# A change to a kernel

A Trainium2 kernel in Tile. Each change is traced through the code before it is run; then its result is given, and at the end why.

## The inputs

From the reference program:

~~~python
D_MODEL = 1024
BATCH = 1
SEQ = 512
DEPTH = 2
HEAD_DIM = 64
ROPE_THETA = 10000.0
NORM_EPS = 1e-6
BLOCK = 128
A_HEADS = 6
IDX_HEADS = 8
IDX_DIM = 64
TOPK_MAX = 256
B_GROUPS = ((128, 1), (512, 4), (2048, 16))
B_HEADS_PER_GROUP = 4
B_HEADS = B_HEADS_PER_GROUP * len(B_GROUPS)
C_HEADS = 8
C_KV_HEADS = 2
C_WINDOW = 128
N_BRANCHES = 3
D_FF = 4 * D_MODEL
IN_WIDTHS = (A_HEADS * HEAD_DIM, HEAD_DIM, HEAD_DIM,
             IDX_HEADS * IDX_DIM, IDX_DIM, IDX_HEADS,
             B_HEADS * HEAD_DIM, B_HEADS * HEAD_DIM, B_HEADS * HEAD_DIM,
             C_HEADS * HEAD_DIM, C_KV_HEADS * HEAD_DIM, C_KV_HEADS * HEAD_DIM,
             N_BRANCHES * D_MODEL)
IN_WIDTH = sum(IN_WIDTHS)
SB_HEADS = 4
MLA_HEADS = 4
RWKV_HEADS = 8
SB_WIDTH = SB_HEADS * HEAD_DIM
MLA_WIDTH = MLA_HEADS * HEAD_DIM
RWKV_WIDTH = RWKV_HEADS * HEAD_DIM
MIX_WIDTH = SB_WIDTH + MLA_WIDTH + RWKV_WIDTH
MLA_Q_LORA = 192
MLA_KV_LORA = 128
MLA_NOPE_DIM = 64
MLA_ROPE_DIM = 32
def setup_inputs(seed=0):
    out = dict(first_inputs(seed))
    for name, value in second_inputs(seed + 1).items():
        if name != "x":
            out[name + "_2"] = value
    return out
def setup_inputs(seed=0):
    import zlib
    import numpy as np
    out = dict(_drawn_inputs(seed))
    spreads = {}
    factors = {'idx_k_norm': 3.262,
     'sinks': 8.0,
     'mla_q_norm_2': 8.0,
     'mla_kv_norm_2': 8.0,
     'rwkv_w2_2': 3.809,
     'rwkv_a0_2': 6.695,
     'rwkv_gn_g_2': 8.0,
     'rwkv_gn_b_2': 8.0,
     'ffn_conv_b_2': 8.0}
    for name, (base, spread) in spreads.items():
        noise = np.random.default_rng([zlib.crc32(name.encode()), seed]).standard_normal(out[name].shape)
        drawn = base * np.exp(spread * noise) if base else spread * noise
        out[name] = __import__('jax').numpy.asarray(drawn.astype(out[name].dtype))
    for name, factor in factors.items():
        out[name] = (out[name] * factor).astype(out[name].dtype)
    return out
~~~

## The kernel

This version passes the check below. Parts that the changes do not touch are left out, as marked.

~~~python
import numpy as np
from contextlib import ExitStack
import concourse.bass as bass
import concourse.tile as tile
from concourse import mybir
F32 = mybir.dt.float32
F32R = mybir.dt.float32r
I32 = mybir.dt.int32
AF = mybir.ActivationFunctionType
OP = mybir.AluOpType
AX = mybir.AxisListType
S = 512
D = 1024
NT = S // 128
# ... lines 15 to 90 left out
    at = {"wa": rw + 1536 + N, "gd": rw + 1664 + N, "m0": 768 + N, "m2": 960 + N,
          "m1": np.concatenate([896 + np.arange(64), 1088 + np.arange(32), np.full(32, -1)])}
# ... lines 93 to 111 left out
        self.at, self.parts, self.n = {}, [], 0
    def add(self, name, v):
        v = np.asarray(v, np.float32).reshape(-1, 128)
        self.at[name] = (self.n, v.shape[0])
# ... lines 116 to 152 left out
def layout(ins):
# ... lines 154 to 193 left out
    ct = np.cos(ang).astype(f)
# ... lines 195 to 210 left out
class Clock:
# ... lines 212 to 220 left out
    def keys(ap):
        ap = plain(ap)
        pitch = max(ap.ap[0][0], 1)
        lo = ap.offset % pitch
        hi = lo
        for st, n in list(ap.ap)[1:]:
            d = st * (n - 1)
            lo, hi = lo + min(d, 0), hi + max(d, 0)
        return [(ap.tensor.name, q) for q in range(max(lo * 4 // pitch, 0), min(hi * 4 // pitch, 3) + 1)]
    def ready(self, ap):
        return max(self.w.get(n, (0.0, None))[0] for n in self.keys(ap))
    def done(self, ap):
        return max(x.get((ap.tensor.name, q), (0.0, None))[0] for q in range(4) for x in (self.w, self.r))
# ... lines 234 to 265 left out
        two = op in ("tensor_scalar", "tensor_copy") and not psum
# ... lines 267 to 273 left out
        more = self.TO_PE if e == "tensor" else 0.0
        ki, ko = [n for x in ins for n in self.keys(x)], [n for x in outs for n in self.keys(x)]
        for n, at in [(n, self.w) for n in ki + ko] + [(n, self.r) for n in ko]:
# ... lines 277 to 296 left out
class Flow:
# ... lines 298 to 301 left out
    def keep(self, n):
        self.kept += n - self.cur.kept
        self.cur.kept = n
# ... lines 305 to 307 left out
    def urgent(self, gen):
        self.urgents.append(Task(gen))
# ... lines 310 to 345 left out
    def until(self, cond, when=None):
        ck = self.clock
        while True:
# ... lines 349 to 354 left out
            if cond():
                nxt.append(when())
# ... lines 357 to 359 left out
class Stream:
    LOADS, PARTS, AHEAD, EXTRA = 4, 3, 3, 1
    def __init__(self, K, tiles):
        self.K, self.tiles = K, tiles
# ... lines 364 to 373 left out
    def splitter(self):
        K = self.K
        nc, ck = K.nc, K.clock
        while self.ns < len(self.tiles):
# ... lines 378 to 385 left out
            t = self.st.pop(self.ns)
            while ck.ready(t) > K.flow.now:
                yield "at", ck.ready(t)
            if own:
# ... lines 390 to 393 left out
                self.ring.append(self.ns)
# ... lines 395 to 397 left out
            for H, L, x in parts:
                nc.scalar.activation(H, x, AF.Copy)
# ... lines 400 to 402 left out
            self.parts[self.ns] = [(H, L) for H, L, _ in parts]
# ... lines 404 to 406 left out
            if sums and sums[0] is not None:
                scr = K.ch(name="scr", shape=(128, 2, 128))
                for k in range(4):
                    nc.scalar.activation(scr, t.rearrange("p (o k c) -> p k o c", o=2, k=4)[:, k], AF.Copy,
# ... lines 411 to 414 left out
    def next(self):
        if self.k == 8:
            self.K.flow.until(lambda: self.nu in self.parts,
                              lambda: max(self.K.clock.ready(p[1]) for p in self.parts[self.nu]))
            self.cur = self.parts.pop(self.nu)
# ... lines 420 to 423 left out
        s = slice(i * 128, (i + 1) * 128)
# ... lines 425 to 432 left out
class Held(list):
    def __init__(self, ws, n):
        self.ws, self.n = ws, n
    def __getitem__(self, k):
        while len(self) <= k:
            self.append(self.ws.next())
            self.last = self.ws.nu - 1
        return list.__getitem__(self, k)
HALF = slice(0, 256), slice(256, 512)
ROT = [(i + 16) % 32 for i in range(32)]
class Chunk:
    def __init__(self, ap, slot, arena):
        self.ap, self.slot, self.arena = ap, slot, arena
        self.tensor = ap.tensor
        arena.clock.start_at(ap, arena.since[slot])
    def __del__(self):
        self.arena.since[self.slot] = self.arena.clock.done(self.ap)
        self.arena.free.append(self.slot)
# ... lines 451 to 454 left out
    def rearrange(self, *a, **k):
        return self.ap.rearrange(*a, **k)
def slot(xs, i):
    return lambda v: xs.__setitem__(i, v)
def full(xs):
    return all(x is not None for x in xs)
def plain(x):
    return x.ap if isinstance(x, Chunk) else x
class Arena:
# ... lines 464 to 470 left out
    def take(self, shape, dt, name):
        slot = min(self.free, key=lambda i: self.since[i])
        self.free.remove(slot)
        return Chunk(self.pool.tile(list(shape), dt, name=name, tag=f"{self.name}{slot}", bufs=1), slot, self)
# ... lines 475 to 490 left out
class Kern:
    SPARE = 14
    NX = 3
    RK = 0, 0, 0, 0, 0
# ... lines 495 to 500 stand in the diff
    EX = 3, 3, 4
    def __init__(self, tc, A, at, out, dbg=None, stop=None):
        self.clock = Clock()
        self.tc, self.nc, self.A, self.at, self.out = tc, Engines(tc.nc, self.clock), A, at, out
        self.dbg, self.stop = dbg or {}, stop
        self.flow = Flow(self.clock)
        self.label = None
    def ch(self, dt=F32, name="c", shape=(128, 512)):
        f = self.flow
        if f.cur is not None and f.cur.kept:
            f.keep(f.cur.kept - 1)
        return self.free.take(shape, dt, name)
    def need(self, n):
        f = self.flow
        while f.cur.kept < n:
            if len(self.free) - f.kept >= n - f.cur.kept:
                f.keep(n)
            else:
                yield None
    def room(self, n):
        self.flow.until(lambda: len(self.free) - self.flow.kept >= n)
    def bank(self, shape=(128, 512)):
# ... lines 523 to 526 left out
    def take(self, shape=(128, 512)):
        while len(self.pfree) < 2 or self.pfree.when() > self.flow.now + 0.3:
            yield None
        return self._bank(shape)
    def sm(self, n, name, bufs=4, dt=F32):
        return self.sp.tile([128, n], dt, name=name, tag=f"s{n}_{name}", bufs=bufs)
# ... lines 533 to 546 left out
    def split(self, x, scale=None):
        nc = self.nc
        H, L = self.ch(F32R, "h"), self.ch(F32R, "l")
        if scale is None:
            nc.scalar.activation(H, x, AF.Copy)
# ... lines 552 to 556 left out
    def split_g(self, x, put, scale=None):
# ... lines 558 to 560 left out
        if scale is None:
            nc.scalar.activation(H, x, AF.Copy)
# ... lines 563 to 568 left out
        put((H, L))
        yield 0.6
    def block(self, xs, w=None, half=None, pt=None):
        nc, flow = self.nc, self.flow
# ... lines 573 to 575 left out
        c = slice(0, S) if half is None else HALF[half]
# ... lines 577 to 591 left out
    def pair(self, xs):
        nc, flow = self.nc, self.flow
        ws = [self.ws.hold(8) for _ in range(2)]
        pts = [self.bank() for _ in range(2)]
# ... lines 596 to 608 left out
    def blocks_n(self, xs, halves, n):
        if not halves:
            for _ in range(n):
# ... lines 612 to 615 left out
        for i in range(n):
            ws.append(self.ws.hold(8))
            pts.append(self.block(xs, ws[i], 0))
        while pts:
            w = ws.pop(0)
            yield self.block(xs, w, 1, pts.pop(0))
# ... lines 622 to 626 left out
    def norm_chunk(self, x, j, first=False):
# ... lines 628 to 631 left out
        yield from self.split_g(x, slot(xs, j), self.col(self.ngain, j))
# ... lines 633 to 642 left out
    def col_sums(self, ps, lhs, rhs, n):
        for i in range(NT):
            self.nc.tensor.matmul(ps[:, i, :n], lhs[:, i * 128:(i + 1) * 128], rhs, start=True, stop=True)
    def bcast(self, nat):
# ... lines 647 to 668 left out
        ps = yield from self.take((128, 4, 1))
# ... lines 670 to 684 left out
    def setup(self, es):
# ... lines 686 to 690 left out
        self.sp = es.enter_context(tc.tile_pool(name="sp", bufs=2))
# ... lines 692 to 719 left out
        self.ident, self.ones = cst[:, :128], cst[:, 128:]
# ... lines 721 to 729 left out
    def rope_tables(self):
# ... lines 731 to 742 left out
        c2 = float(np.float32(np.floor((2 * np.pi - c1) * 2 ** 20) / 2 ** 20))
# ... lines 744 to 760 left out
    def rope_g(self, pt, T, put, scale=None):
# ... lines 762 to 785 left out
    def transposed(self, x):
        pt = yield from self.take((128, 4, 128))
        for i in range(NT):
            self.nc.tensor.transpose(pt[:, i, :], x[:, i * 128:(i + 1) * 128], self.ident)
        yield 0.5
        return pt
    def values_g(self, pt, put, n=128):
# ... lines 793 to 801 left out
        tr = yield from self.transposed(x)
# ... lines 803 to 841 left out
        ps = []
# ... lines 843 to 870 left out
        on = self.ch(name="on")
# ... lines 872 to 886 left out
        pt = yield from self.take((128, 4, 128))
# ... lines 888 to 901 left out
    def workers(self, jobs, n, rank=1):
        q = list(jobs)
        def work():
            while q:
                yield from q.pop(0)
                self.flow.keep(0)
        for _ in range(n):
            self.flow.add(work(), rank)
# ... lines 910 to 977 left out
    def jobs_a(self, aq, K, masks, OT, done):
        jobs = []
# ... lines 980 to 989 left out
    def jobs_c(self, cq, B, M, nsnk, snk, l, OT, done):
        jobs = []
# ... lines 992 to 1005 left out
    def dilated_values(self, pt, g, put):
# ... lines 1007 to 1011 left out
        nc.vector.tensor_tensor(x, pt, self.rstdB, op=OP.mult)
        del pt
        yield 0.6
        tr = yield from self.take((128, 4, 128))
# ... lines 1016 to 1028 left out
        runs = [(0, (0, 1)), (1, (2, 3))] if g == 0 else [(0, (0, 1, 2, 3))]
# ... lines 1030 to 1055 left out
        for s, at in sc:
# ... lines 1057 to 1083 left out
        for p, at in pts:
# ... lines 1085 to 1107 left out
    def dilated_out(self, B, OT, done):
# ... lines 1109 to 1113 left out
        ps = yield from self.take((128, 4, 128))
# ... lines 1115 to 1121 left out
        ps = yield from self.take((128, 4, 16))
# ... lines 1123 to 1125 left out
        nat = self.sp.tile([128, 4, 2, 2, 4], F32, name="dnat", bufs=1)
# ... lines 1127 to 1147 left out
        ps = yield from self.take((128, 4, 128))
# ... lines 1149 to 1154 left out
        ps = yield from self.take((128, 4, 8))
# ... lines 1156 to 1197 left out
        nc.scalar.activation(x, pt, AF.Identity, bias=0.0, scale=self.col(f"idx{l}"))
# ... lines 1199 to 1236 left out
    def first_layer(self, l):
        nc, A, flow = self.nc, self.A, self.flow
# ... lines 1239 to 1251 left out
        two = self.pair(xs) if l == 0 else [self.block(xs)]
# ... lines 1253 to 1269 left out
        def b_part(sp):
            for g in range(3):
                for n in "qkv":
                    self.room(4)
                    pt = self.block(xs)
                    put = lambda t, n=n, g=g: Bd.__setitem__((n, sp, g), t)
# ... lines 1276 to 1308 left out
        def branch(b, OT, done, ndone):
            gs = [None] * 8
            for j in range(8):
# ... lines 1312 to 1316 left out
                if b < 2:
                    flow.urgent(gated_g(self.block(OT), gs, j, b))
            if b == 2:
                flow.until(lambda: len(done) == ndone)
                OT = self.all_parts(OT)
                for j in range(8):
                    flow.urgent(gated_g(self.block(OT), gs, j, b))
        b_part(0)
        cq, B = [None] * 4, {}
        for j in range(4):
            self.room(8)
            flow.urgent(self.rope_g(self.block(xs), T, slot(cq, j)))
        flow.urgent(self.rope_g(self.block(xs), T, lambda t, B=B: B.__setitem__("ck", t)))
        flow.urgent(self.values_g(self.block(xs), lambda t, B=B: B.__setitem__("vc", t)))
        nc.vector.tensor_scalar(nsnk, snk, -1.0, None, op0=OP.mult)
        OTc, dc = [], []
        self.workers(self.jobs_c(cq, B, M, nsnk, snk, l, OTc, dc), 2)
# ... lines 1334 to 1353 left out
        for j in range(8):
            flow.urgent(res_g(self.block(m), j, f"h{l}a"))
        del m, gated_g
        xs = self.nxs
        flow.urgent(self.norm_rstd(square=True))
        acc = [None] * 8
        def up_g(pt, put):
# ... lines 1361 to 1367 left out
            yield from self.split_g(r, put)
        def acc_g(pt, j):
            yield from self.need(1)
            a = self.ch(name="pacc")
            nc.scalar.activation(a, pt, AF.Copy)
# ... lines 1373 to 1384 left out
        for half in range(2):
            hid = [None] * 16
            for f in range(16):
                flow.urgent(up_g(self.block(xs), slot(hid, f)))
# ... lines 1389 to 1392 left out
            for j in range(8):
                pt = self.block(hid)
                flow.urgent(acc_g(pt, j) if half == 0 else down_g(pt, j))
# ... lines 1396 to 1402 left out
    def between(self):
        nc, A, flow = self.nc, self.A, self.flow
        self.xs = self.nxs
        flow.urgent(self.norm_rstd())
        self.two = self.kp.tile([128, 2], F32, name="two")
# ... lines 1408 to 1420 left out
    def scaled(self, pt, p=slice(0, 128), scale=1.0):
# ... lines 1422 to 1427 left out
    def spill(self):
# ... lines 1429 to 1432 left out
        while x:
# ... lines 1434 to 1436 left out
            self.side.dma_start(self.xd[8 - len(x)], x.pop(0))
    def fill(self):
        self.x = []
        for j in range(8):
            x = self.ch(name="x")
            self.side.dma_start(x, self.xd[j])
            self.x.append(x)
# ... lines 1444 to 1447 left out
    def shifted_g(self, pt, mu, put, norm):
        nc = self.nc
        if norm:
            c = yield from self.scaled(pt)
            del pt
            yield 0.6
            yield from self.need(1)
            p = self.ch(name="tp")
        else:
            yield from self.need(2)
            c, p = self.ch(name="tc"), self.ch(name="tp")
            nc.scalar.activation(c, pt, AF.Copy)
            del pt
            yield 0.5
        nc.scalar.activation(p[:, :1], c[:, :1], AF.Copy, scale=-1.0)
        nc.gpsimd.tensor_tensor(p[:, 1:], c[:, :S - 1], c[:, 1:], op=OP.subtract)
        yield 1.2
        yield 0.6
# ... lines 1466 to 1471 stand in the diff
        self.xs = None
        R = {"k": [None] * 4, "r": [None] * 4, "v": [None] * 4}
        lora = [self.ch(name="lora") for _ in range(2)]
# ... lines 1475 to 1478 left out
        mu = lambda i: self.col(f"mu{l}", i)
# ... lines 1480 to 1489 left out
        flow.add(self.rwkv_prep(l, R), self.RK[0])
        flow.add(self.rwkv_inverse(R), self.RK[1])
        for _ in range(2):
            flow.add(self.rwkv_pairs(R), self.RK[2])
        flow.add(self.rwkv_state(l, R), self.RK[3])
        flow.add(self.rwkv_out(l, R, OTr, dr), self.RK[4])
        four = self.blocks_n(xs, l > 0, self.NA[0])
        for i, n in enumerate(ORDER):
            pt = next(four) if i < self.NA[0] else self.block(xs)
            j = int(n[1]) if n[1].isdigit() else 0
            if n[0] == "m":
                flow.urgent(self.mla_block(l, pt, j, mc))
            elif n[0] == "s":
                flow.urgent(self.sb_block(pt, j, sbx, l == 0))
            elif n == "wa":
                flow.urgent(self.shifted_g(pt, mu(0), put_wa, l == 0))
# ... lines 1506 to 1512 stand in the diff
                    pass
            if n == self.MLA:
# ... lines 1515 to 1518 left out
        self.sb(l, sbx, OTs, ds, lambda: len(dm) == NT and "KR" in R)
        del sbx, mc
        flow.until(lambda: len(dm) == len(ds) == NT)
# ... lines 1522 to 1533 left out
        def rest_g(pt, j, h):
# ... lines 1535 to 1540 left out
            while h not in ln["pm"]:
                yield None
            nc.vector.tensor_tensor(x[:, c], x[:, c], ln["pm"][h][:, :256], op=OP.subtract)
# ... lines 1544 to 1556 left out
            if ln["c"][h] == 8:
                del ln["pm"][h]
            yield 0.4
        def mean_g(h, o):
            while "wB" not in R:
# ... lines 1562 to 1568 left out
                nc.vector.tensor_scalar(wB, w[:, 4, :, None].to_broadcast([128, 4, 128]), 1.0 / D, None, op0=OP.mult)
# ... lines 1570 to 1573 left out
            pm = yield from self.take()
            for m in range(4):
                nc.tensor.matmul(pm[:, :256], R["wB"][:, m, :], o[m][:, c], start=(m == 0), stop=False)
            while not all(first):
                yield None
            nc.tensor.matmul(pm[:, :256], self.mean, self.lacc[:, c], start=False, stop=True)
            self.ln["pm"][h] = pm
            del pm
            yield 0.5
        for j in range(8):
            flow.urgent(part_g(self.block(o), j))
# ... lines 1585 to 1588 left out
        for h in range(2):
            flow.until(lambda: len(dr) >= 2 * h + 2)
            if h == 0:
                self.room(8)
                o = [(self.ch(F32R, "h"), self.ch(F32R, "l"), [False, False]) for _ in range(4)]
            for m in range(4):
                self.split_half(OTr[m], o[m], h)
            flow.urgent(mean_g(h, list(OTr)))
# ... lines 1597 to 1600 left out
            for j in range(8):
                if h == 0:
                    ws.append(self.ws.hold(4))
                flow.urgent(rest_g(self.block(o, ws[j], h), j, h))
# ... lines 1605 to 1607 left out
            flow.urgent(self.lnorm_g(h))
        del o, ws, OTr, OTs, OTm, R
        def act_g(pt, f, put):
# ... lines 1611 to 1620 left out
            put(c)
            yield 0.5
        def gate_g(pt, c, put):
            while not c:
                yield None
            t = c.pop()
# ... lines 1627 to 1629 left out
            yield from self.split_g(t, put)
# ... lines 1631 to 1633 left out
        for f in range(22):
            c = []
            flow.urgent(act_g(next(four) if f < self.NA[1] // 2 else self.block(xs), f, c.append))
            flow.urgent(gate_g(next(four) if f < self.NA[1] // 2 else self.block(xs), c, slot(hid, f)))
            if f == self.NA[1] // 2 - 1:
                for _ in four:
# ... lines 1640 to 1642 left out
        def res_g(pt, j, h=None):
            c = slice(0, S) if h is None else HALF[h]
# ... lines 1645 to 1651 left out
        for j in range(6):
            flow.urgent(res_g(self.block(hid), j))
        self.ws.extra = self.EX[2]
        w = {}
        for h in range(2):
            for j in (6, 7):
                if h == 0:
                    w[j] = self.ws.hold(22)
                flow.urgent(res_g(self.block(hid, w[j], h), j, h))
# ... lines 1661 to 1672 left out
    def lsum(self, j, h):
        nc, ln = self.nc, self.ln
        hs = (0, 1) if h is None else (h,)
        if h is None and (ln["n"][0] > 0) == (ln["n"][1] > 0):
            hs = (None,)
# ... lines 1678 to 1691 left out
    def center_g(self, h):
# ... lines 1693 to 1696 left out
        pm = yield from self.take()
# ... lines 1698 to 1724 left out
        ps = yield from self.take((128, 2, 1))
# ... lines 1726 to 1779 left out
    def mla_block(self, l, pt, a, mc):
        nc = self.nc
        p = slice(0, 64 if a == 1 else 128)
# ... lines 1783 to 1790 left out
        if a == 1:
            kr = mc["kr"] = self.ch(name="kr")
            nc.scalar.activation(kr[64:96], pt[64:96], AF.Copy)
        mc["sq", a], mc["cg", a] = sq, cg
        yield 1.0
    def mla(self, l, mc, OT, done):
        nc, A, flow = self.nc, self.A, self.flow
        T, Q, K, V = {}, {}, {}, []
# ... lines 1799 to 1803 left out
        def prep():
# ... lines 1805 to 1813 left out
            for i in range(NT):
                t = slice(i * 128, (i + 1) * 128)
# ... lines 1816 to 1827 left out
            q = [self.ch(name="mq") for _ in range(4)]
            for m in range(3):
# ... lines 1830 to 1833 left out
                if m < 2:
                    nc.scalar.activation(q[2 * m][:64], pt[:64], AF.Copy)
                    nc.scalar.activation(q[2 * m + 1][:64], pt[64:], AF.Copy)
                    del pt
                    yield 1.0
                else:
                    ro = []
                    yield from self.rope_g(pt, T, ro.append)
                    del pt
                    yield 0.1
                    for h in range(4):
                        nc.scalar.activation(q[h][64:96], ro[0][32 * h:32 * h + 32], AF.Copy)
# ... lines 1846 to 1851 left out
            nc.scalar.activation(rB, pb, AF.Copy)
            del pb, uqA, uqB, ro, q
            yield 0.5
            k = [self.ch(name="mk") for _ in range(4)]
# ... lines 1856 to 1864 left out
            r = slice(64, 96)
# ... lines 1866 to 1875 left out
            for a in range(2):
# ... lines 1877 to 1882 left out
                nc.vector.tensor_tensor(v, pt, rs[:, 1, 2 * a:2 * a + 2, None].to_broadcast([128, 2, 256]), op=OP.mult)
                del pt
                V.append(v)
                yield 0.6
        del C, Sn
        flow.urgent(prep())
        jobs = []
        for i in range(NT):
            def make(h, i=i):
                n = (i + 1) * 128
# ... lines 1893 to 1899 stand in the diff
            t = yield from self.scaled(pt, scale=0.125 if n < 2 else 1.0)
            yield from self.need(1)
        else:
            yield from self.need(2)
            t = self.ch(name="sbx")
            nc.scalar.activation(t, pt, AF.Copy, scale=0.125 if n < 2 else 1.0)
        del pt
        yield 0.5
        if n >= 4:
            yield 0.1
            tr = yield from self.transposed(t)
            t = self.ch(name="sbv", shape=(128, 4, 128))
            nc.scalar.activation(t, tr, AF.Copy)
            del tr
            yield 0.5
        qkv[n // 2][n % 2] = t
    def sb(self, l, qkv, OT, done, gate):
        q, k, v = qkv
        past = self.const(512, 256)
# ... lines 1919 to 1925 stand in the diff
        n = (i + 1) * 128
        dg = slice(n - 128, n)
        def job(h):
# ... lines 1929 to 1931 left out
                yield None
            if st["o"] is None:
# ... lines 1934 to 1940 stand in the diff
            w, kp = self.ch(name="w"), self.ch(name="kp")
            nc.scalar.activation(kp[:, :n], ps[:, :n], AF.Sigmoid, scale=-1.0)
# ... lines 1943 to 1948 left out
            nc.vector.tensor_tensor_scan(cum[:, n - 2::-1], kp[:, n - 1:0:-1], self.zeros(n - 1), 1.0,
                                         op0=OP.mult, op1=OP.add)
# ... lines 1951 to 1956 stand in the diff
                nc.tensor.transpose(pt[:, a * 128:(a + 1) * 128], w[:, a * 128:(a + 1) * 128], self.ident)
            yield n / 1200.0
            yield from self.need(1)
            p = self.ch(name="pT")
            nc.scalar.activation(p[:, :n], pt[:, :n], AF.Copy)
# ... lines 1962 to 1970 left out
            if st["n"] == 4:
                yield from self.out_tile(st, 4, OT, i)
                done.append(i)
        return [job(h) for h in range(4)]
    def rwkv_prep(self, l, R):
        nc = self.nc
        K = INV_SQRT_E_HALF
# ... lines 1978 to 1987 left out
        def decay(j):
            yield from self.need(5)
            lora, wa = R["lora"], R["wa"]
            cj = slice(j * 128, (j + 1) * 128)
            pw = yield from self.take()
            nc.tensor.matmul(pw, lora[0][:64, cj], wa[:64], start=True, stop=True)
            yield 0.9
            u, cs = self.ch(name="u"), self.ch(name="cs")
            nc.scalar.activation(u, pw, AF.Tanh, bias=hw[:, j:j + 1], scale=0.5)
            del pw
            yield 0.5
            nc.vector.tensor_scalar(u, u, 1.0, None, op0=OP.add)
            for c in range(NT):
                t = slice(c * 128, (c + 1) * 128)
                nc.vector.tensor_tensor_scan(cs[:, t], u[:, t], self.zeros(128), 0.0, op0=OP.add, op1=OP.add)
            pa = yield from self.take()
            nc.tensor.matmul(pa, lora[0][64:, cj], wa[64:], start=True, stop=True)
            yield 0.9
            a = ag[j] = self.ch(name="a")
            nc.scalar.activation(a, pa, AF.Tanh, bias=ha[:, j:j + 1], scale=0.5)
            del pa, lora, wa
            bm = self.sp.tile([128, 2, 4], F32, name="bm", bufs=4)
            nc.vector.tensor_scalar(bm[:, 0], cs[:, 63::128], K, None, op0=OP.mult)
            nc.vector.tensor_scalar(bm[:, 1], cs[:, 63::128], -K, None, op0=OP.mult)
            yield 0.5
            E2, E3 = self.ch(name="E2"), self.ch(name="E3")
            nc.vector.tensor_scalar(a, a, 0.5, 0.5, op0=OP.mult, op1=OP.add)
            for c in range(NT):
                t = slice(c * 128, (c + 1) * 128)
                nc.scalar.activation(E2[:, t], cs[:, t], AF.Exp, bias=bm[:, 0, c:c + 1], scale=-K)
                nc.scalar.activation(E3[:, t], cs[:, t], AF.Exp, bias=bm[:, 1, c:c + 1], scale=K)
                if c == 1:
                    yield 0.6
            nc.scalar.activation(ep[:, j], bm[:, 0], AF.Exp)
            nc.scalar.activation(em[:, j], bm[:, 1], AF.Exp)
            e2[j], e3[j] = E2, E3
# ... lines 2024 to 2030 stand in the diff
                yield None
            yield from self.need(1)
            if pn is None:
                pn = yield from self.take((128, 4, 8))
# ... lines 2035 to 2037 left out
            self.col_sums(pn[:, :, 2 * j:2 * j + 2], q, self.two, 2)
            yield 1.0
        n2 = self.sp.tile([128, 4, 8], F32, name="n2", bufs=2)
        nc.vector.tensor_scalar(n2, pn, 1e-12, None, op0=OP.max)
        del pn, q
# ... lines 2043 to 2045 left out
        for i in range(NT):
            nc.tensor.transpose(pr[:8, i * 128:(i + 1) * 128], rn[:, i, :], self.ident)
# ... lines 2048 to 2051 left out
        nc.scalar.activation(rT[:8], pr[:8], AF.Copy)
# ... lines 2053 to 2055 left out
        R.pop("wa")
        R["lora"][0] = None
        f = self.sp.tile([128, 4, 4], F32, name="fdec", bufs=2)
        for j in range(4):
            nc.vector.tensor_tensor(f[:, j, :3], e2[j][:, 127:511:128], em[:, j, 1:], op=OP.mult)
# ... lines 2061 to 2075 stand in the diff
            R["k"][j] = R["r"][j] = ag[j] = None
            kk, t = self.ch(name="kk"), self.ch(name="t")
            nc.vector.tensor_scalar(t, a, -1.0, self.col(f"k_a{l}", j), op0=OP.add, op1=OP.mult)
            yield 0.9
            nc.vector.scalar_tensor_tensor(kk, k, self.col(f"k_k{l}", j), rb, op0=OP.mult, op1=OP.mult)
            del rb
            nc.vector.scalar_tensor_tensor(k, t, 1.0, k, op0=OP.add, op1=OP.mult)
            yield 1.0
            nc.gpsimd.tensor_tensor(a, kk, a, op=OP.mult)
            nc.vector.scalar_tensor_tensor(t, r, self.col(f"r_k{l}", j), k, op0=OP.mult, op1=OP.mult)
            E2, E3 = e2[j], e3[j]
            e2[j] = e3[j] = None
            for c2 in range(2):
                s = slice(c2 * 256, c2 * 256 + 256)
                KR[j][c2] = self.ch(name="KR", shape=(128, 2, 2, 128))
                kv, ev = kk[:, s].rearrange("p (c t) -> p c t", c=2), E2[:, s].rearrange("p (c t) -> p c t", c=2)
                nc.vector.tensor_tensor(KR[j][c2][:, :, 0, 1:], kv[:, :, 1:], ev[:, :, :127], op=OP.mult)
# ... lines 2093 to 2100 stand in the diff
                s = slice(c2 * 256, c2 * 256 + 256)
                nc.vector.tensor_tensor(KR[j][c2][:, :, 1, :], r[:, s].rearrange("p (c t) -> p c t", c=2),
# ... lines 2103 to 2119 stand in the diff
        Dm = [self.ch(name="D", shape=(128, 16, 32)) for _ in range(2)]
        def gather(c, g):
            for qd in range(4):
                p = slice(32 * qd, 32 * qd + 32)
                for hf in range(2):
                    a0 = 32 * qd + 16 * hf
                    u0 = 8 * c + 4 * g
                    nc.scalar.activation(Dm[hf][p, :, u0:u0 + 4].rearrange("p t u -> p u t"),
                                         AT[c][g][p, :, a0:a0 + 16], AF.Copy)
                if qd == 1:
                    yield 0.6
        last = None
        for c in range(NT):
# ... lines 2133 to 2139 stand in the diff
                nc.vector.tensor_tensor(t, ps, msk[:, None, :128].to_broadcast([128, 4, 128]), op=OP.mult)
                del ps, t
# ... lines 2142 to 2147 left out
        Du = [self.ch(name="Du", shape=(128, 16, 32)) for _ in range(2)]
        X = [self.ch(name="X", shape=(128, 16, 32)) for _ in range(2)]
# ... lines 2150 to 2156 left out
        tmp = [self.ch(name="tmp") for _ in range(2)]
        for jc in range(31):
# ... lines 2159 to 2161 left out
            for hf in range(2):
# ... lines 2163 to 2167 left out
                nc.vector.tensor_tensor(tv, Du[hf][:, lo:, jc:jc + 1].to_broadcast([128, m, w]),
                                        row[:, None, :].to_broadcast([128, m, w]), op=OP.mult)
                todo.append((X[hf][:, lo:, :w], tv))
# ... lines 2171 to 2179 left out
        def expand(c, g):
# ... lines 2181 to 2184 left out
            for qd in range(4):
                p = slice(32 * qd, 32 * qd + 32)
                for hf in range(2):
                    a0 = 32 * qd + 16 * hf
                    u0 = 8 * c + 4 * g
                    nc.scalar.activation(tt[p, :, a0:a0 + 16],
                                         Du[hf][p, :, u0:u0 + 4].rearrange("p t u -> p u t"), AF.Copy)
# ... lines 2192 to 2194 left out
            for lev in range(2):
                px = yield from self.take((128, 4, 128))
                for j in range(4):
                    nc.tensor.transpose(px[:, j, :], tt[:, j, :], self.ident)
                yield from self.need(2)
                xn, ab = self.ch(name="xn", shape=(128, 4, 128)), self.ch(name="ab", shape=(128, 4, 128))
                nc.gpsimd.tensor_tensor(ab, AT[c][g].ap, low[:, None, lev * 128:lev * 128 + 128]
                                        .to_broadcast([128, 4, 128]), op=OP.mult)
                yield 0.5
                nc.scalar.activation(xn, px, AF.Copy)
                del px
# ... lines 2206 to 2211 left out
                nc.scalar.activation(un, pu, AF.Copy)
# ... lines 2213 to 2223 left out
        self.workers([expand(c, g) for c in range(NT) for g in range(2)], self.NX, self.RK[1])
    def rwkv_pairs(self, R):
        nc = self.nc
        bf = [slice(0, 64), slice(64, 128)]
        while "Du" not in R or not full(R["v"]):
            yield None
        while R.setdefault("pc", 0) < NT:
            c = R["pc"]
# ... lines 2232 to 2272 stand in the diff
        Ms = None
        while "KR" not in R:
# ... lines 2275 to 2277 left out
        KR = R["KR"]
        for c in range(NT):
# ... lines 2280 to 2286 stand in the diff
                if c:
                    nc.tensor.matmul(px[:, 2 * j:2 * j + 2, :], KR[j][c // 2][:, c % 2, 0, :], Ms[:, j, :],
# ... lines 2289 to 2295 stand in the diff
            xn = self.ch(name="xn", shape=(128, 8, 64))
            nc.scalar.activation(xn, px, AF.Copy, scale=-1.0)
            del px
            yield 0.5
            pS = yield from self.take()
            for h in range(8):
                nc.tensor.matmul(pS[:, hs[h]], R["TT", c, h % 2][:, h // 2, :], xn[:, h, :], start=True, stop=True)
            yield 1.7
            yield from self.need(1)
            sa = self.ch(name="sa")
            nc.scalar.activation(sa, pS, AF.Copy)
            del pS, xn
            yield 0.5
            if c + 1 < NT:
                pm = yield from self.take((128, 4, 128))
# ... lines 2311 to 2317 stand in the diff
                if c:
                    nc.tensor.matmul(py[:, 2 * j:2 * j + 2, :], KR[j][c // 2][:, c % 2, 1, :], Ms[:, j, :],
# ... lines 2320 to 2328 stand in the diff
                yield from self.need(3)
                fb, Mn = self.ch(name="fb", shape=(128, 4, 128)), self.ch(name="Ms", shape=(128, 4, 128))
                nc.gpsimd.tensor_tensor(fb, blk[:, None, :128].to_broadcast([128, 4, 128]),
                                        R["f"][:, :, c:c + 1].to_broadcast([128, 4, 128]), op=OP.mult)
                if c:
                    nc.vector.tensor_tensor(Mn, Ms.ap, pm, op=OP.add)
                    nc.vector.tensor_tensor(Mn, Mn, fb, op=OP.mult)
                else:
                    nc.vector.tensor_tensor(Mn, pm, fb, op=OP.mult)
                Ms = Mn
                del Mn, fb, pm
            yield from self.need(1)
            y = self.ch(name="y", shape=(128, 8, 64))
            sm = self.sm(8, "gs")
            nc.vector.tensor_reduce(sm, py, axis=AX.X, op=OP.add)
# ... lines 2344 to 2357 stand in the diff
        while ("TT", 0, 0) not in R:
            yield None
# ... lines 2360 to 2363 left out
            self.side.dma_start(t, bass.AP(tensor=gn.tensor, offset=gn.offset + l * 1024 + i * 512, ap=[[0, 128], [1, 512]]))
        for c in range(NT):
# ... lines 2366 to 2372 stand in the diff
            yield 0.5
            s2 = self.sm(8, "gs2")
            nc.vector.tensor_reduce(s2, yq, axis=AX.X, op=OP.add)
# ... lines 2376 to 2383 stand in the diff
            yf, qf = y.rearrange("p h d -> p (h d)"), yq.rearrange("p h d -> p (h d)")
            nc.vector.tensor_tensor(yf, yf, gng, op=OP.mult)
            yield 1.2
            nc.vector.tensor_tensor(yf, yf, gnb, op=OP.add)
            nc.vector.tensor_tensor(yf, yf, qf, op=OP.add)
            while "gd" not in R:
                yield None
            pg = yield from self.take()
# ... lines 2392 to 2398 stand in the diff
            del y, yf
    def run(self):
        nc = self.nc
        with ExitStack() as es:
            self.setup(es)
            self.norm_start("attn_norm0")
            for j in range(8):
                self.flow.urgent(self.norm_chunk(self.h[j], j, True))
            self.sin = self.cos = None
            self.flow.urgent(self.rope_tables())
# ... lines 2409 to 2422 left out
def body(tc, A, at, out, dbg=None, stop=None):
# ... lines 2424 to 2428 left out
    arrays, at = layout(inputs)
# ... lines 2430 to 2439 left out
~~~

## The check

Each version is built for the chip and then run in the instruction-level simulator with its race detector on. The run must end, and the outputs must be finite and agree with the reference within bounds. A version can fail by a data race, a semaphore race, a deadlock, NaN or inf, wrong values, a read of memory that it has not written, or a refusal by the build. The simulator fills memory that was never written with NaN and refuses most reads of bytes that still belong to an earlier tile. Tile gives a tile its slot at its first write; tiles of one tag take their slots in the order in which the code first writes them, while other ready work may be reordered; a deadlock over slots is found when the kernel is built.

## Change 1, to the kernel above

~~~diff
--- before.py
+++ after.py
@@ -495,6 +495,7 @@
     MLA = "m2"
     SIDE = "sync"
     LATE = 12
+    NW = 3, 3, 2, 2
     NCH = 79
     NA = 5, 6
     SLACK = 3.0, 1.0
@@ -1466,6 +1467,16 @@
         nc.vector.scalar_tensor_tensor(p, p, mu, c, op0=OP.mult, op1=OP.add)
         put(p)
         yield 0.6
+    def turned_g(self, pt, mu, put, norm):
+        t = []
+        yield from self.shifted_g(pt, mu, t.append, norm)
+        del pt
+        yield from self.need(1)
+        v = self.ch(name="vt", shape=(128, 4, 128))
+        tr = yield from self.transposed(t.pop())
+        self.nc.scalar.activation(v, tr, AF.Copy)
+        put(v)
+        yield 0.5
     def second_layer(self, l):
         nc, A, flow = self.nc, self.A, self.flow
         xs = self.xs
@@ -1506,7 +1517,8 @@
             elif n == "gd":
                 flow.urgent(self.shifted_g(pt, mu(1), put_gd, l == 0))
             else:
-                flow.urgent(self.shifted_g(pt, mu({"k": 2, "r": 6, "v": 10}[n[0]] + j), slot(R[n[0]], j), l == 0))
+                g = self.turned_g if n[0] == "v" else self.shifted_g
+                flow.urgent(g(pt, mu({"k": 2, "r": 6, "v": 10}[n[0]] + j), slot(R[n[0]], j), l == 0))
             del pt
             if i == self.NA[0] - 1:
                 for _ in four:
@@ -1893,7 +1905,7 @@
                 return [(Q["q"][h][:96, i * 128:(i + 1) * 128], K["k"][h][:96, :n], causal[:, (3 - i) * 128:],
                          [V[a // 2][:, a % 2, h * 64:(h + 1) * 64] for a in range(i + 1)])], h, None
             jobs += self.tile_jobs(4, make, 4, OT, i, done, scale=qs[:, i:i + 1], gate=lambda: len(V) == 2)
-        self.workers(jobs, 3)
+        self.workers(jobs, self.NW[0])
     def sb_block(self, pt, n, qkv, norm):
         nc = self.nc
         if norm:
@@ -1919,7 +1931,7 @@
         jobs = []
         for i in range(NT):
             jobs += self.sb_jobs(i, q, k, v, past, OT, done, lambda: gate() and full(q) and full(k) and full(v))
-        self.workers(jobs, 3)
+        self.workers(jobs, self.NW[1])
     def sb_jobs(self, i, q, k, v, past, OT, done, gate):
         nc = self.nc
         st = {"o": None, "n": 0, "den": None}
@@ -1934,7 +1946,7 @@
                 self.nout -= 1
                 st["o"] = self._bank((128, 512))
             b = slice((h % 2) * 64, (h % 2) * 64 + 64)
-            yield from self.need(4)
+            yield from self.need(3)
             ps = yield from self.take()
             nc.tensor.matmul(ps[:, :n], q[h // 2][b, i * 128:(i + 1) * 128], k[h // 2][b, :n], start=True, stop=True)
             yield n / 600.0
@@ -1951,6 +1963,7 @@
             nc.vector.tensor_tensor(w[:, dg], w[:, dg], past[:, :128], op=OP.mult)
             nc.vector.tensor_tensor(w[:, :n], w[:, :n], cum[:, :n], op=OP.mult)
             del kp, cum
+            self.flow.keep(1)
             yield 0.6 + n / 320.0
             pt = yield from self.take()
             for a in range(i + 1):
@@ -2024,7 +2037,7 @@
             left[0] -= 1
             del u, cs, a, E2, E3
             yield 0.2
-        self.workers([decay(j) for j in range(4)], 2, self.RK[0])
+        self.workers([decay(j) for j in range(4)], self.NW[2], self.RK[0])
         pn = None
         for j in range(4):
             while R["k"][j] is None:
@@ -2061,15 +2074,15 @@
         R["f"] = f
         yield 0.5
         KR = [[None, None] for _ in range(4)]
-        bh, kh = [None] * 4, [None] * 4
+        BK = [[None, None] for _ in range(4)]
         bon = self.sp.tile([128, 4, 8], F32, name="bon", bufs=2)
-        R["bon"], R["bh"], R["kh"], R["KR_"] = bon, bh, kh, KR
+        R["bon"], R["BK"], R["pn"] = bon, BK, []
         R["msk"] = self.const(1538, 512)
         left[0] = 4
         def keys(j):
             while R["r"][j] is None:
                 yield None
-            yield from self.need(4)
+            yield from self.need(6)
             rb = yield from self.take()
             nc.tensor.matmul(rb, sel[:8, j * 128:(j + 1) * 128], rT[:8], start=True, stop=True)
             k, a, r = R["k"][j], ag[j], R["r"][j]
@@ -2093,8 +2106,11 @@
                 nc.vector.tensor_tensor(KR[j][c2][:, :, 0, 0:1], kv[:, :, 0:1], ep[:, j, 2 * c2:2 * c2 + 2, None],
                                         op=OP.mult)
             yield 1.2
-            nc.gpsimd.tensor_tensor(a, a, E3, op=OP.mult)
-            nc.gpsimd.tensor_tensor(k, k, E3, op=OP.mult)
+            for c2 in range(2):
+                s = slice(c2 * 256, c2 * 256 + 256)
+                BK[j][c2] = self.ch(name="BK", shape=(128, 2, 256))
+                nc.gpsimd.tensor_tensor(BK[j][c2][:, 0], a[:, s], E3[:, s], op=OP.mult)
+                nc.gpsimd.tensor_tensor(BK[j][c2][:, 1], k[:, s], E3[:, s], op=OP.mult)
             pb = yield from self.take((128, 4, 2))
             self.col_sums(pb, t, self.two, 2)
             for c2 in range(2):
@@ -2103,17 +2119,16 @@
                                         E2[:, s].rearrange("p (c t) -> p c t", c=2), op=OP.mult)
             yield 1.8
             nc.vector.tensor_copy(bon[:, :, 2 * j:2 * j + 2], pb)
-            bh[j], kh[j] = a, k
             left[0] -= 1
             if not left[0]:
                 R["KR"] = KR
-        self.workers([keys(j) for j in range(4)], 2, self.RK[0])
+        self.workers([keys(j) for j in range(4)], self.NW[3], self.RK[0])
     def rwkv_inverse(self, R):
         nc = self.nc
         bf = [slice(0, 64), slice(64, 128)]
         while "KR" not in R:
             yield None
-        KR, bh = R["KR"], R["bh"]
+        KR, BK = R["KR"], R["BK"]
         yield from self.need(10)
         msk = R["msk"]
         AT = [[None, None] for _ in range(NT)]
@@ -2133,7 +2148,7 @@
             for g in range(2):
                 ps = yield from self.take((128, 4, 128))
                 for j in range(4):
-                    nc.tensor.matmul(ps[:, j, :], bh[j][bf[g], c * 128:(c + 1) * 128],
+                    nc.tensor.matmul(ps[:, j, :], BK[j][c // 2][bf[g], 0, c % 2 * 128:c % 2 * 128 + 128],
                                      KR[j][c // 2][bf[g], c % 2, 0, :], start=True, stop=True)
                 yield 0.9
                 t = AT[c][g] = self.ch(name="AT", shape=(128, 4, 128))
@@ -2232,41 +2247,52 @@
             R["pc"] += 1
             while len(self.free) - self.flow.kept < (0 if c <= R.get("yc", 0) else self.SPARE):
                 yield None
-            yield from self.need(11)
-            KR, msk = R["KR"], R["msk"]
-            ct = slice(c * 128, (c + 1) * 128)
+            yield from self.need(8)
+            KR, BK, msk = R["KR"], R["BK"], R["msk"]
+            ct = slice(c % 2 * 128, c % 2 * 128 + 128)
             AB = []
-            for h in range(8):
-                j, b = h // 2, bf[h % 2]
-                ps = yield from self.take()
-                nc.tensor.matmul(ps[:, :128], R["bh"][j][b, ct], KR[j][c // 2][b, c % 2, 1, :], start=True, stop=True)
-                nc.tensor.matmul(ps[:, 128:384], R["kh"][j][b, ct], KR[j][c // 2][b, c % 2].rearrange("p a t -> p (a t)"),
-                                 start=True, stop=True)
-                yield 0.6
-                yield from self.need(1)
-                t = self.ch(name="AB")
-                nc.vector.tensor_tensor(t[:, :384], ps[:, :384], msk[:, 128:512], op=OP.mult)
+            for i in range(6):
+                ps = yield from self.take((128, 4, 128))
+                if i < 2:
+                    for a in range(4):
+                        j, b = 2 * i + a // 2, bf[a % 2]
+                        nc.tensor.matmul(ps[:, a, :], BK[j][c // 2][b, 0, ct], KR[j][c // 2][b, c % 2, 1, :],
+                                         start=True, stop=True)
+                else:
+                    for a in range(2):
+                        nc.tensor.matmul(ps[:, 2 * a:2 * a + 2, :], BK[i - 2][c // 2][bf[a], 1, ct],
+                                         KR[i - 2][c // 2][bf[a], c % 2], start=True, stop=True)
+                yield 0.9
+                t = self.ch(name="AB", shape=(128, 4, 128))
+                if i < 2:
+                    nc.vector.tensor_tensor(t, ps, msk[:, None, 128:256].to_broadcast([128, 4, 128]), op=OP.mult)
+                else:
+                    nc.vector.tensor_tensor(t.rearrange("p (a b) t -> p a (b t)", a=2),
+                                            ps.rearrange("p (a b) t -> p a (b t)", a=2),
+                                            msk[:, None, 256:512].to_broadcast([128, 2, 256]), op=OP.mult)
                 AB.append(t)
                 del ps, t
-                yield 0.4
+                yield 0.6
             nat = []
-            for src in (R["v"], R["bh"], R["kh"]):
+            for i in range(2):
                 px = yield from self.take((128, 4, 128))
                 for j in range(4):
-                    nc.tensor.transpose(px[:, j, :], src[j][:, ct], self.ident)
+                    nc.tensor.transpose(px[:, j, :], BK[j][c // 2][:, i, ct], self.ident)
                 yield 0.4
-                yield from self.need(1)
                 t = self.ch(name="nat")
                 nc.scalar.activation(t.rearrange("p (a b) -> p a b", a=4), px, AF.Copy)
                 nat.append(t)
                 del px, t
                 yield 0.5
             R["AB", c], R["nat", c] = AB, nat
-            del AB, nat, src, KR, msk
-            R["pn"] = R.get("pn", 0) + 1
-            if R["pn"] == NT:
-                for n in ("v", "bh", "kh", "msk"):
-                    R[n] = None
+            R["pn"].append(c)
+            for i in range(2):
+                if c // 2 == i and {2 * i, 2 * i + 1} <= set(R["pn"]):
+                    for j in range(4):
+                        BK[j][i] = None
+            del AB, nat, KR, BK, msk
+            if len(R["pn"]) == NT:
+                R["msk"] = None
     def rwkv_state(self, l, R):
         nc = self.nc
         hs = [slice(h * 64, h * 64 + 64) for h in range(8)]
@@ -2280,7 +2306,8 @@
             while any(k not in R for k in (("nat", c), ("TT", c, 0), ("TT", c, 1))):
                 yield None
             AB = R.pop(("AB", c))
-            vN, bN, kN = R["nat", c]
+            bN, kN = R.pop(("nat", c))
+            V = R["v"]
             xn, sa, y = {}, None, None
             px = yield from self.take((128, 8, 64))
             for j in range(4):
@@ -2289,7 +2316,7 @@
                                      start=True, stop=True)
                 for g in range(2):
                     h = 2 * j + g
-                    nc.tensor.matmul(px[:, h, :], AB[h][:, 128:256], vN[:, hs[h]], start=not c, stop=True,
+                    nc.tensor.matmul(px[:, h, :], AB[2 + j][:, 2 * g, :], V[j][:, c, hs[g]], start=not c, stop=True,
                                      skip_group_check=True)
             yield 2.5
             yield from self.need(2)
@@ -2311,7 +2338,7 @@
                 for j in range(4):
                     cj = slice(j * 128, (j + 1) * 128)
                     nc.tensor.matmul(pm[:, j, :], bN[:, cj], sa[:, cj], start=True, stop=False)
-                    nc.tensor.matmul(pm[:, j, :], kN[:, cj], vN[:, cj], start=False, stop=True)
+                    nc.tensor.matmul(pm[:, j, :], kN[:, cj], V[j][:, c, :], start=False, stop=True)
                 yield 1.7
             py = yield from self.take((128, 8, 64))
             for j in range(4):
@@ -2320,9 +2347,9 @@
                                      start=True, stop=True)
                 for g in range(2):
                     h = 2 * j + g
-                    nc.tensor.matmul(py[:, h, :], AB[h][:, :128], sa[:, hs[h]], start=not c, stop=False,
+                    nc.tensor.matmul(py[:, h, :], AB[h // 4][:, h % 4, :], sa[:, hs[h]], start=not c, stop=False,
                                      skip_group_check=True)
-                    nc.tensor.matmul(py[:, h, :], AB[h][:, 256:384], vN[:, hs[h]], start=False, stop=True,
+                    nc.tensor.matmul(py[:, h, :], AB[2 + j][:, 2 * g + 1, :], V[j][:, c, hs[g]], start=False, stop=True,
                                      skip_group_check=True)
             yield 3.0
             if c + 1 < NT:
@@ -2344,14 +2371,13 @@
             nc.vector.tensor_scalar(sm, sm, 1.0 / 64, None, op0=OP.mult)
             nc.vector.tensor_tensor(y, py, sm[:, :, None].to_broadcast([128, 8, 64]), op=OP.subtract)
             R["y", c] = y
-            R["nat", c] = vN
             R["yc"] = c + 1
             if c % 2:
                 for j in range(4):
                     KR[j][c // 2] = None
             R.pop(("TT", c, 0))
             R.pop(("TT", c, 1))
-            del py, AB, vN, bN, kN, sa, y
+            del py, AB, bN, kN, sa, y
             yield 2.0
     def rwkv_out(self, l, R, OT, done):
         nc = self.nc
@@ -2366,7 +2392,7 @@
             while ("y", c) not in R:
                 yield None
             ct = slice(c * 128, (c + 1) * 128)
-            y, vN = R.pop(("y", c)), R.pop(("nat", c))
+            y = R.pop(("y", c))
             yield from self.need(1)
             yq = self.ch(name="yq", shape=(128, 8, 64))
             nc.scalar.activation(yq, y, AF.Square)
@@ -2376,8 +2402,9 @@
             nc.vector.tensor_scalar(s2, s2, 1.0 / 64, 64e-5, op0=OP.mult, op1=OP.add)
             rg = self.rsqrt(s2, (128, 8), "rg")
             yield 0.8
-            nc.vector.tensor_tensor(yq, vN.rearrange("p (h d) -> p h d", h=8),
-                                    R["bon"][:, c, :, None].to_broadcast([128, 8, 64]), op=OP.mult)
+            for j in range(4):
+                nc.vector.tensor_tensor(yq[:, 2 * j:2 * j + 2], R["v"][j][:, c].rearrange("p (h d) -> p h d", h=2),
+                                        R["bon"][:, c, 2 * j:2 * j + 2, None].to_broadcast([128, 2, 64]), op=OP.mult)
             yield 0.6
             yield 0.6
             nc.vector.tensor_tensor(y, y, rg[:, :, None].to_broadcast([128, 8, 64]), op=OP.mult)
@@ -2392,7 +2419,7 @@
             nc.tensor.matmul(pg, R["gd"][:, ct], R["lora"][1], start=True, stop=True)
             yield 1.2
             nc.vector.tensor_tensor(yf, yf, pg, op=OP.mult)
-            del pg, yq, vN, qf
+            del pg, yq, qf
             yield 0.6
             yield from self.to_parts(yf, 4, OT, c)
             done.append(c)
~~~

### Trace

**Step 1. The hunks, in order.**
- a. Adds `NW = 3, 3, 2, 2`, used by the four `self.workers` calls.
- b. New `turned_g`: shifts a v block, transposes it into a PSUM tile (128,4,128), and copies it to chunk `vt`.
- c. `second_layer` sends "v" blocks to `turned_g`, so `R["v"][j]` becomes token-major.
- d. `sb_jobs`: `need(4)` becomes `need(3)`, and `flow.keep(1)` is added after `del kp, cum`.
- e. `rwkv_prep`: `bh`, `kh` give way to chunks `BK[j][c2]` of shape (128,2,256). `R["pn"]` becomes a list and `keys` uses `need(6)`.
- f. `rwkv_inverse`: lhsT is now read from `BK`.
- g. `rwkv_pairs`: six PSUM tiles (128,4,128) replace eight per-head tiles. It has new masks, two `nat` transposes, `need(8)` and a release of `BK`.
- h. `rwkv_state`: new indices into `AB` and `V`, and `nat` is popped here.
- i. `rwkv_out`: four multiplies read `R["v"][j][:, c]`.

**Step 2. `NW`.** The values 3, 3, 2, 2 equal the old literals 3, 3, 2, 2 in the order mla, sb, decay, keys. Nothing moves.

**Step 3. `turned_g`.** `transposed` writes `pt[:, i, :]` from `x[:, i*128:(i+1)*128]` for i = 0..3. So `v[t, c, f]` holds token c·128+t and feature f of block j, and ScalarE may read PSUM for the copy. `v` is fully written before `put(v)`, and `rwkv_pairs` still gates on `full(R["v"])`. The argument `pt` now stays referenced by `turned_g` until `shifted_g` ends, which holds a bank slightly longer. It is released by `del pt` before the next `take`.

**Step 4. `BK` writes and the inverse.** For c2 = 0, `BK[j][0][:, 0] = a[:, 0:256]·E3[:, 0:256]` and `[:, 1]` is the same for `k`. For c2 = 1 the columns are 256:512. Both halves of every chunk are written, all operands are in SBUF, and GpSimd is legal for them. `t` took `r·r_k·k` before this point, as it did before the change. The inverse reads c = 0 at `BK[j][0][.., 0, 0:128]`, c = 1 at 128:256, and c = 3 at `BK[j][1][.., 0, 128:256]`. These are the old columns c·128. The inverse keeps one `bf[g]` for all four matmuls into a given `ps`. Could `BK[j][i] = None` come before the inverse reads it? `rwkv_pairs` starts only after `"Du" in R`; the line that sets that key is left out, but `Du` is built after the `AT` loop.

**Step 5. Values in `rwkv_pairs`.**
- i = 0: a = 0..3 gives (j, b) = (0, 0:64), (0, 64:128), (1, 0:64), (1, 64:128), which are heads 0..3. i = 1 gives heads 4..7. The mask is `msk[128:256]`, which matches the old `t[:, :128]`.
- i = 2..5: j = i−2, `ps[:, 2a:2a+2]` holds kh·KR with both KR halves, 256 columns, masked by `msk[256:512]`. This matches the old columns 128:384.

The state reads `AB[h // 4][:, h % 4]`, `AB[2 + j][:, 2 * g]` and `AB[2 + j][:, 2 * g + 1]`. These are the old `[:128]`, `[128:256]` and `[256:384]` of head 2j+g. The arithmetic agrees.

**Step 6. Neighbours on TensorE in `rwkv_pairs`.** The tile `take((128, 4, 128))` is 4·128·4 = 2048 bytes per partition, exactly one bank. Each matmul's lhsT is 64 partitions by 128 columns, so its output covers all 128 partitions and all four quadrants. For c = 0, i = 0:
- a = 0: operands on partitions 0:64, output bytes 0..511.
- a = 1: operands on partitions 64:128, output bytes 512..1023.
- a = 2: partitions 0:64 again, bytes 1024..1535.
- a = 3: partitions 64:128, bytes 1536..2047.

The Trainium skill, "TensorE: Matmul & The Clock Gate", states that the row tile follows the start partition of `lhsT`/`rhs`, and that matmuls in different row groups run concurrently. So a = 0 and a = 1 are different row tiles writing the same bank and quadrants.

Does anything order them? Their column ranges are disjoint, there is no data dependence, and no wait or other instruction stands between them in the `for a` loop. Program-order completion does not prevent overlap in time. Tile gives two TensorE instructions queue order only, and that is not enough across row tiles.

The Trainium skill, "PSUM — Partial Sum Buffer", states that two TensorE writes from different row tiles of one tiling mode into one bank × quadrant raise the collision error at four or more fp32 columns. Here each write is 128 columns. The branch i ≥ 2 repeats the pattern with `bf[0]` then `bf[1]`, 256 columns each, in one bank. It recurs for c = 1, 2, 3 and in both layers.

The removed loop took a fresh `ps` for each head, and both of its matmuls used the same `b`. That separation by bank is what the change removes. This is a bank conflict on every schedule.

**Step 7. Written-bits in that tile.** Every matmul there has `start=True, stop=True`. Each one clears the bits and overwrites its own columns, so the data of earlier columns stays. No accumulation is lost.

**Step 8. State and output reads.** `V[j][:, c, hs[g]]` has g ∈ {0, 1}, so `hs[g]` is 0:64 or 64:128, inside the 128 columns. It equals the old `vN[:, hs[2j+g]]`. `V[j][:, c, :]` equals `vN[:, cj]`. These matmuls use 128 partitions from 0, a single row tile. `R["v"]` is no longer cleared, so `rwkv_out` finds it. `yq[:, 2j:2j+2]` covers heads 0..7 for j = 0..3, and `bon[:, c, 2j:2j+2]` has the matching shape (128,2,64) after broadcast.

**Step 9. Chunk counts.**
- `rwkv_pairs` takes 6 + 2 = 8 chunks against `need(8)`.
- `keys` takes kk, t, two KR and two BK, which is 6 against `need(6)`.
- `sb_jobs` shows w, kp and a `cum` whose allocation is left out, then `keep(1)` followed by `need(1)` for `pT`.

The v chunks now live to the end of the layer, and `keep(1)` can raise the reservation without checking the free count. Whether 79 chunks suffice at the peak cannot be summed from the printed lines. A stall or an empty arena at build time remains possible, but no printed line shows one.

**Step 10. Weighing.** Indices, masks and first writes all close, so wrong values or unwritten reads are not expected. A build-time shortage of chunks is only possible. The alternation of row tiles 0:64 and 64:128 into one PSUM bank in step 6 is certain from the first call of `rwkv_pairs`. The forecast is a PSUM bank conflict reported as a data race.

Verdict before the run: it fails with a data race (chance of passing: 14 in 100).

### Result

The version failed with a data race.

~~~text
PsumBankConflict: PSUM bank conflict (core 0): PE WRITE(ps_16078) and the earlier PE WRITE(ps_16078) both use PSUM bank 2, partitions 0-31, and nothing orders them: the earlier instruction is PE instruction #8659 and engine PE is only synchronized with PE instructions through #8643. PSUM collision: two Tensor Engine matmuls from different row tiles (stationary operands at SBUF partitions 0 and 64, tiling mode 64x128) write the same PSUM bank quadrant (partitions 0-127 and 0-127) without ordering. The PE array runs different row tiles of one tiling mode concurrently; on trn2 this is NRT error 1004 (PSUM_COLLISION) at 4 or more fp32 columns per matmul and silently wrong sums at 1-2 columns.
Prior Instruction I-16079 :  PE Matmult out=[dt.float32@ps_16078_set:[[512, 128], [1, 128]]] in=[dt.float32@KR_14828_set+128:[[512, 64], [1, 128]], dt.float32@BK_14867_set:[[512, 64], [1, 128]]] start_tensor_calc=True stop_tensor_calc=True tile_size=(64, 128) tile_position=(0, 0) 
Current Instruction I-16080 :  PE Matmult out=[dt.float32@ps_16078_set+128:[[512, 128], [1, 128]]] in=[dt.float32@KR_14828_set+32896:[[512, 64], [1, 128]], dt.float32@BK_14867_set+32768:[[512, 64], [1, 128]]] start_tensor_calc=True stop_tensor_calc=True tile_size=(64, 128) tile_position=(64, 0) 
~~~

## Trying a fix

Step 6 found this fault. `ps_16078` is the tile of i < 2 in `rwkv_pairs`; I-16079 (a = 0) reads partitions 0:64 and I-16080 (a = 1) reads 64:128, both into bank 2. The i ≥ 2 branch alternates `bf[a]` likewise.

~~~diff
--- before.py
+++ after.py
@@ -2256,11 +2256,12 @@
                 if i < 2:
                     for a in range(4):
-                        j, b = 2 * i + a // 2, bf[a % 2]
+                        j, b = a, bf[i]
                         nc.tensor.matmul(ps[:, a, :], BK[j][c // 2][b, 0, ct], KR[j][c // 2][b, c % 2, 1, :],
                                          start=True, stop=True)
                 else:
                     for a in range(2):
-                        nc.tensor.matmul(ps[:, 2 * a:2 * a + 2, :], BK[i - 2][c // 2][bf[a], 1, ct],
-                                         KR[i - 2][c // 2][bf[a], c % 2], start=True, stop=True)
+                        j, b = 2 * (i % 2) + a, bf[i // 2 - 1]
+                        nc.tensor.matmul(ps[:, 2 * a:2 * a + 2, :], BK[j][c // 2][b, 1, ct],
+                                         KR[j][c // 2][b, c % 2], start=True, stop=True)
                 yield 0.9
                 t = self.ch(name="AB", shape=(128, 4, 128))
@@ -2317,5 +2318,5 @@
                 for g in range(2):
                     h = 2 * j + g
-                    nc.tensor.matmul(px[:, h, :], AB[2 + j][:, 2 * g, :], V[j][:, c, hs[g]], start=not c, stop=True,
+                    nc.tensor.matmul(px[:, h, :], AB[2 + 2 * g + j // 2][:, j % 2 * 2, :], V[j][:, c, hs[g]], start=not c, stop=True,
                                      skip_group_check=True)
             yield 2.5
@@ -2348,7 +2349,7 @@
                 for g in range(2):
                     h = 2 * j + g
-                    nc.tensor.matmul(py[:, h, :], AB[h // 4][:, h % 4, :], sa[:, hs[h]], start=not c, stop=False,
+                    nc.tensor.matmul(py[:, h, :], AB[g][:, j, :], sa[:, hs[h]], start=not c, stop=False,
                                      skip_group_check=True)
-                    nc.tensor.matmul(py[:, h, :], AB[2 + j][:, 2 * g + 1, :], V[j][:, c, hs[g]], start=False, stop=True,
+                    nc.tensor.matmul(py[:, h, :], AB[2 + 2 * g + j // 2][:, j % 2 * 2 + 1, :], V[j][:, c, hs[g]], start=False, stop=True,
                                      skip_group_check=True)
             yield 3.0
~~~

Each of the six tiles now takes its operands from one partition half: `bf[i]` for i < 2, then `bf[0]` for i = 2, 3 and `bf[1]` for i = 4, 5. No bank mixes row tiles. The state reads head 2j + g at the matching places, so values should hold. Tile and chunk counts stay 6 and 8. The remaining risk is a shortage of the 79 chunks or another fault that the conflict hid, which seems smaller than the case for passing. Chance of passing: 84 in 100.

The patched version passed the check.

The run bears out the cause, and the patch cures the fault: each `ps` is now written from one row tile, with no wait added. It keeps all of the change, with six `ps` tiles and eight chunks for each `c` in `rwkv_pairs`. The feared shortage of chunks did not appear. The `i ≥ 2` hunk was not tested alone, and the patched version was not run on a chip.

## Why change 1 failed

The rule, in the message and in the Trainium skill, "PSUM — Partial Sum Buffer": two TensorE writes from different row tiles of one tiling mode must not share a bank × quadrant unsynchronised.

A chip would show the fault too: that skill page reports error 1004 at four or more fp32 columns, and these writes have at least 128.

The trace in hindsight. The forecast was right, and step 6 decided it. It also flagged the `i ≥ 2` branch, which the message does not report and the patched version changes as well. Step 4 rested on the left-out line that sets `"Du"`, and step 9 on the left-out allocation of `cum`. Step 9 put the release of the v chunks too late: `del o, ws, OTr, OTs, OTm, R` drops `R` before the `act_g` and `gate_g` blocks, not at the end of the layer. Step 9's doubt over 79 chunks is settled: the patched version keeps the same chunk counts, was built and passed.

To carry over. When matmuls with 64-partition operands are packed into one PSUM tile, check that all matmuls into that bank start their `lhsT`/`rhs` on the same partition; group them by row tile, one bank per row tile.
